# A change to a kernel

A Trainium2 kernel in raw Bass. Each change is traced through the code before it is run; then its result is given, and at the end why.

## The inputs

From the reference program:

~~~python
D_MODEL = 1024
BATCH = 1
SEQ = 512
DEPTH = 2
GRID_W = 64
D_MIX = D_MODEL
ATTN_WIDTH = D_MIX // 2
SSD_WIDTH = D_MIX - ATTN_WIDTH
HEAD_DIM = 64
N_Q_HEADS = ATTN_WIDTH // HEAD_DIM
N_KV_HEADS = 2
KV_WIDTH = N_KV_HEADS * HEAD_DIM
Q_BLOCK = 128
ROPE_THETA = 10000.0
ROPE_AXIS_DIM = HEAD_DIM // 2
SSD_HEAD_DIM = 64
SSD_HEADS = SSD_WIDTH // SSD_HEAD_DIM
SSD_GROUPS = 2
D_STATE = 128
D_CONV = 5
CONV_PAD = D_CONV // 2
CHUNK = 128
CONV_CH = SSD_WIDTH + 2 * SSD_GROUPS * D_STATE
DT_MIN = 0.001
DT_MAX = 0.1
D_IN_PROJ = ATTN_WIDTH + 2 * KV_WIDTH + SSD_WIDTH + CONV_CH + 2 * SSD_HEADS
D_FF = -(-8 * D_MODEL // (3 * 256)) * 256
EPS = 1e-6
DEPTH_2 = 1
HG_HEADS = 8
HG_HEAD_DIM = 128
HG_WIDTH = HG_HEADS * HG_HEAD_DIM
HG_CHUNK = 64
LRU_WIDTH = D_MODEL
LRU_HEADS = 8
LRU_HEAD_DIM = LRU_WIDTH // LRU_HEADS
LRU_CONV = 4
LRU_C = 8.0
CONV_WIDTH = D_MODEL
CONV_KERNEL = 31
N_BRANCH = 3
D_FF_2 = 2816
_first_inputs = second_inputs
_narrow_inputs = second_inputs
def setup_inputs(seed=0):
    out = dict(first_inputs(seed))
    for name, value in second_inputs(seed + 1).items():
        if name != "x":
            out[name + "_2"] = value
    return out
def setup_inputs(seed=0):
    import zlib
    import numpy as np
    out = dict(_drawn_inputs(seed))
    spreads = {}
    factors = {'q_norm_w': 8.0,
     'k_norm_w': 8.0,
     'cv_dw_b_2': 3.15,
     'cv_ln_g_2': 5.155,
     'cv_ln_b_2': 5.108}
    for name, (base, spread) in spreads.items():
        noise = np.random.default_rng([zlib.crc32(name.encode()), seed]).standard_normal(out[name].shape)
        drawn = base * np.exp(spread * noise) if base else spread * noise
        out[name] = __import__('jax').numpy.asarray(drawn.astype(out[name].dtype))
    for name, factor in factors.items():
        out[name] = (out[name] * factor).astype(out[name].dtype)
    return out
~~~

## The kernel

This version passes the check below. Parts that the changes do not touch are left out, as marked.

~~~python
import numpy as np
import concourse.bass as bass
from concourse import mybir
F32 = mybir.dt.float32
F32R = mybir.dt.float32r
U8 = mybir.dt.uint8
ALU = mybir.AluOpType
ACT = mybir.ActivationFunctionType
AX = mybir.AxisListType.X
P = 128
T = 512
D = 1024
DT = 8
FT = 22
NH = 8
CH = 4
RAW = 4
SPL = 4
LOOK = 3
SLOT = 1024
HALVES = (slice(0, T // 2), slice(T // 2, T))
LEVELS = (1, 2, 4, 8, 16, 32, 64)
LAST = len(LEVELS) + 2
TAPS = 31
MIX_PART = {"hf": 1024, "hq": 0, "hg": 3072, "ca": 6144, "cb": 7168}
MIX_ORDER = [(what, j + i) for j in range(0, 6, 2) for group in (("hf",), ("hq",), ("hg",), ("ca", "cb")) for i in range(2) for what in group]
MIX_ORDER += [(what, j) for group in (("hf", "hq", "hg"), ("ca", "cb")) for j in (6, 7) for what in group]
IN_ORDER = (4, 0, 10, 11, 12, 13, 14, 15, 1, 2, 3, 16, 17)
TINY = 2.0 ** -63
NORM_FFN = (1, 3, 5, 7)
ADD_FFN = (1, 3, 4, 6)
ADD_SCALE = (1.0, 1.0, 1.0, 1.0, 0.5, 1.0, 0.5)
AFTER_FFN = {2: 0, 5: 1, 6: 2, 8: 3}
AFTER_NORM = {1: 2, 3: 5, 5: 6, 7: 8}
TOKEN_NORM = (0, 2, 6)
GROUP = {
    **dict.fromkeys(["dtT", "vT", "xT", "bT", "zT", "pT"], "turn"),
    **dict.fromkeys(["add", "hadd"], "add"),
    **dict.fromkeys(["xscale", "hscale"], "xscale"),
    **dict.fromkeys(["sum", "hsum", "rmm", "romm", "cmm", "mean"], "ones"),
    **dict.fromkeys(["sq", "hsq", "rsq", "rosq", "csq"], "square"),
    **dict.fromkeys(["root", "hroot", "rroot", "roroot", "croot"], "rooted"),
    **dict.fromkeys(["hlo", "flo", "ylo", "yls"], "xlow"),
    **dict.fromkeys(["hhi", "fhi", "yhi", "yhs"], "xhigh"),
}
def plan():
    s = []
    def fm(name, i, c0, rows=((0, DT),)):
        for r0, nr in rows:
            s.append((name, i, r0, nr, c0, P))
    def tm(name, i, c0):
        for r0 in range(0, DT, 2):
            s.append((name, i, r0, 2, c0, 512))
# ... lines 54 to 67 left out
    def ffn(a, b):
        for j in range(FT):
            fm(a, 0, j * P)
            fm(a, 0, 2816 + j * P)
        for j in range(DT):
            fm(b, 0, j * P, down)
# ... lines 74 to 86 left out
    def branch(x):
        for j in range(8):
            fm(m, 0, 8192 + x * D + j * P)
            fm("w_branch_2", x, j * P)
# ... lines 91 to 113 left out
SIGNALS = (
    "act_bsig act_bt act_ca act_cbsig act_chain act_conv0 act_cv0 act_cvout act_cvsilu act_dexp act_half act_spread "
    "act_ex act_exp act_fk act_ga act_gact act_gelu act_gln act_gm act_gsilu act_gsq act_high act_lx "
    "act_mu act_prs act_own act_pt act_qsilu act_raw act_root5 act_rooted act_silu act_sof act_square act_tanh act_v act_xb0 "
    "act_xhigh act_uhi act_xsilu act_xta act_yv act_yz act_zsilu dve_acc dve_add dve_cen dve_chain dve_conv dve_cscale "
    "dve_cu dve_da dve_dt dve_gd dve_gi dve_goff dve_gs dve_gt dve_gyb dve_hv dve_low dve_low0 act_high0 dve_mask "
    "dve_macc dve_cacc dve_max dve_merge dve_mul dve_nrm dve_own dve_pick dve_runb pe_run dve_rf dve_rf0 "
    "dve_rcs dve_root5 dve_rope dve_ry dve_scale dve_stadd dve_tap dve_ulo dve_w dve_w45 dve_xbt dve_xc dve_xd dve_xlow dve_xscale "
    "dve_xtd pool_ya dve_yl dve_yv dve_yz dve_zout pe_cums pe_dec pe_gates pe_lp pe_off pe_ones pe_pv pe_qk "
    "pe_ro pe_sc pe_half pe_slot pe_st pe_token pe_turn pe_yb pe_yt act_ytc pool_sac pe_far pe_near dve_up dve_tots dve_warm pe_urow "
).split()
TIMES = {
    "row": (("pe", 0.68),), "trow": (("pe", 1.36),), "sum": (("pe", 0.9),), "sumx": (("pe", 0.86),),
    "rmm": (("pe", 0.86),), "swap": (("sp", 1.8),), "kdup": (("sp", 3.0),), "xT": (("pe", 0.45),), "bT": (("pe", 0.45),), "dtT": (("pe", 0.45),),
    "vT": (("pe", 0.45),), "zT": (("pe", 0.45),), "cums": (("pe", 0.6),), "st": (("pe", 0.87),), "sc": (("pe", 0.45),),
    "run": (("pe", 0.9),), "runa": (("dve", 0.75),), "runb": (("dve", 0.75),), "dec": (("pe", 1.0),), "off": (("pe", 0.87),), "yt": (("pe", 1.75),), "ytc": (("act", 0.6),), "yb": (("pe", 0.45),), "qk": (("pe", 1.2),), "pT": (("pe", 0.45),),
    "pv": (("pe", 0.95),), "lp": (("pe", 0.65),), "near": (("pe", 0.45),), "far": (("pe", 0.9),), "ro": (("pe", 2.1),), "romm": (("pe", 0.86),),
    "gates": (("pe", 1.72),), "mean": (("pe", 0.86),), "cmm": (("pe", 0.86),), "macc": (("dve", 0.7),), "cacc": (("dve", 0.7),),
    "high": (("act", 1.04),), "uhi": (("act", 0.71),), "hhi": (("act", 0.62),), "sq": (("act", 0.61),), "root": (("act", 1.4),),
    "silu": (("act", 0.6),), "fhi": (("act", 0.62),), "zsilu": (("act", 0.65),), "conv0": (("act", 0.69),),
    "xsilu": (("act", 0.69),), "raw": (("act", 0.61),), "v": (("act", 1.0),), "rsq": (("act", 0.6),),
    "rroot": (("act", 1.35),), "xta": (("act", 0.75),), "bt": (("act", 0.61),), "ex": (("act", 0.7),),
# ... lines 136 to 158 left out
HANDOVER = 0.2
LOG_EXP = "natural_log_exp_and_others"
FUNCTIONS = {
# ... lines 162 to 166 left out
AHEAD = 1.0
PR_OF = [i % 3 if i < 8 else (3, 4, 2, 0, 1)[(i - 8) % 5] for i in range(4 * NH)]
PR_BEFORE = {i: max(k for k in range(i) if PR_OF[k] == PR_OF[i]) for i in range(4 * NH) if PR_OF[i] in PR_OF[:i]}
TOKEN_BLOCKS = (((0, 0), (1, 0), (2, 0), (3, 0)), ((0, 1), (0, 2), (0, 3), (1, 1)),
                ((1, 2), (1, 3), (2, 1), (3, 1)), ((2, 2), (3, 2), (2, 3), (3, 3)))
class Order:
    def __init__(self):
# ... lines 174 to 176 left out
        self.functions = None
        self.tokens_wait = False
        self.bank, self.after = {}, {}
        self.emptied, self.bank_end, self.held = {b: [] for b in range(8)}, [0.0] * 8, set()
# ... lines 181 to 187 left out
    def add(self, *step):
        group = GROUP.get(step[0], step[0])
        self.count[group] = self.n[step] = self.count.get(group, 0) + 1
        self.steps.append(step)
        t = self.now
        if FUNCTIONS.get(step[0], self.functions) != self.functions:
            self.functions = FUNCTIONS[step[0]]
            self.engine_end["act"] += 1.28
        for engine, us in TIMES.get(step[0], ()):
            t = self.engine_end[engine] = max(t, self.engine_end[engine]) + us
            if engine == "pe":
                self.now = t
            t += HANDOVER
        self.end[step] = t
        return step
    def take(self, key, ring="main"):
        self.run(lambda: any(b not in self.held for b in self.ring[ring]))
        b = min((b for b in self.ring[ring] if b not in self.held), key=lambda b: self.bank_end[b])
        self.held.add(b)
        self.bank[key], self.after[key] = b, self.emptied[b]
    def free(self, key, *evictions):
        b = self.bank[key]
        self.held.discard(b)
        self.emptied[b] = list(evictions)
        self.bank_end[b] = max(self.end[step] for _, step in evictions)
    def load(self):
        if self.next_load < len(self.slots):
            self.add("load", self.next_load)
            self.next_load += 1
    def advance(self, look=LOOK):
        while self.next_split < min(self.next_slot + look, self.used + SPL, len(self.slots)):
            k = self.next_split
            self.next_split += 1
            self.spawn(self.split(k, self.add("high", k)))
    def split(self, k, high):
        yield from self.until(high)
        self.low[k] = self.add("low", k)
        self.load()
    def slot(self, name, i, r0, c0):
        k = self.next_slot
        self.next_slot += 1
        s = self.slots[k]
        assert s[:3] + (s[4],) == (name, i, r0, c0), (s, name, i, r0, c0)
        self.advance()
        self.run(lambda: k in self.low)
        return k
    def release(self):
        self.used += 1
        self.advance()
    def spawn(self, chain):
        self.chains.append([self.now, chain])
    def resume(self, chain):
        got = next(chain[1], "end")
        if got == "end":
            self.chains = [c for c in self.chains if c is not chain]
        else:
            chain[0] = self.end[got] if isinstance(got, tuple) else self.now + got
    def beat(self):
        while any(c[0] <= self.now for c in self.chains):
            self.resume(min(self.chains, key=lambda c: c[0]))
            self.fill(self.now)
        self.fill(self.now)
    def fill(self, time):
        while self.filler and self.engine_end["dve"] <= time + AHEAD:
            got = next(self.filler[0], "end")
            if got == "end":
                self.filler.pop(0)
            elif got == "later":
                return
    def drain(self):
        while self.filler:
            got = next(self.filler[0], "end")
            if got == "end":
                self.filler.pop(0)
            elif got == "later":
                self.now += 0.5
    def run(self, ready=None):
        while self.chains and not (ready and ready()):
            chain = min(self.chains, key=lambda c: c[0])
            if chain[0] > self.now:
                self.fill(chain[0])
                self.now = max(self.now, chain[0])
            self.resume(chain)
    def until(self, *steps):
        while any(self.end.get(s, self.now + 1) > self.now for s in steps):
            yield 0.1
    def added(self, *steps):
        while any(s not in self.n for s in steps):
            yield 0.1
    def room(self, count=1, ring="side"):
        while sum(b not in self.held and self.bank_end[b] <= self.now for b in self.ring[ring]) < count:
            yield 0.1
    def product(self, p, rhs, name, i, c0, rows=((0, DT),)):
        self.rhs[p] = rhs
        self.take(p)
        for r0, nr in rows:
            k = self.slot(name, i, r0, c0)
            for r in range(nr):
                self.slot_of[p, r0 + r] = (k, r, nr)
                self.add("row", p, r0 + r)
                if r == nr - 1:
                    self.release()
                self.beat()
        self.final[p] = k
# ... lines 292 to 322 left out
    def rescale(self, m, p, r0):
        self.run(lambda: ("root", m) in self.n)
        for j in (r0, r0 + 1):
            self.x["scale", m, j] = self.x_now[j]
            self.add("scale", m, j)
        for j in (r0, r0 + 1):
            self.after["hhi", m, j] = (p, r0)
            self.add("hhi", m, j)
        for j in (r0, r0 + 1):
            self.add("hlo", m, j)
    def new_x(self, m, j):
        x = self.x_now[j]
        if m != 8:
            self.x["uhi", m, j] = self.x["ulo", m, j] = x
            self.add("uhi", m, j)
        self.x["sq", m, j] = x
        self.add("sq", m, j)
        if m != 8:
            self.add("ulo", m, j)
        if j > 0 and (m, j) != (8, DT - 1):
            self.add("acc", m, j)
    def sum_ahead(self):
        yield ("acc", 8, DT - 2)
        yield from self.room(2)
        self.take(("sum", 8, 0), "side")
        self.take(("sum", 8, 1), "side")
        self.add("sumx", 8)
    def mean_square(self, m):
        yield from self.until(("acc", m, DT - 1))
        count = 2 if m in (*TOKEN_NORM, 5) else 1
        if m == 5:
            yield 1.6
        yield from self.room(count)
        for t in range(count):
            self.take(("sum", m, t), "side")
        yield self.add("sum", m)
        done = self.add("root", m)
        for t in range(count):
            self.free(("sum", m, t), ("act_rooted", done))
    def spill(self, i):
        self.x["spill", i] = list(self.x_now)
        self.add("spill", i)
    def restore(self, i):
        for j in range(DT):
            self.x_now[j] = self.add("back", i, j)
    def add_to_x(self, a, m, j):
        self.x["add", a, j] = self.x_now[j]
        self.x_now[j] = self.add("add", a, j)
        self.free(("out", a, j), ("dve_add", self.x_now[j]))
        self.new_x(m, j)
        if m == 8 and j == DT - 2:
            self.spawn(self.sum_ahead())
# ... lines 375 to 414 left out
            self.add("hrow", p, r, 1)
            if i == nr - 1:
                self.release()
            self.beat()
        self.spawn(self.last_half(1))
    def last_half(self, h):
        self.add("hadd", h)
        yield self.add("hsq", h)
        yield from self.added(("sumx", 8))
        yield self.add("hsum", h)
        self.add("hroot", h)
        for j in range(DT):
            self.add("hscale", h, j)
            if j % 2:
                self.add("hstore", h, j - 1)
    def rotated(self, l, t):
        self.spawn(self.turned(l, t))
        if t > 0:
            yield from self.until(("rmm", l, t - 1))
# ... lines 434 to 446 left out
    def turned(self, l, t):
        if t > 1:
            yield from self.added(("rope", l, t - 2))
        yield self.add("swap", l, t)
        yield 1.2
        if t > 0:
            yield from self.added(("rope", l, t - 1))
        self.add("rcs", l, t)
# ... lines 455 to 493 left out
    def attention(self, l):
        yield from self.until(("v", l))
        for u in range(NH // 2 * CH):
            yield from self.until(("kdup", l), ("rope", l, 1 + u // 4))
            if u >= 1:
                yield from self.added(("qk", l, u - 1))
            if u >= 2:
                yield from self.until(("exp", l, 2 * u - 3))
            while self.tokens_wait:
                yield 0.1
            self.spawn(self.pair_chunk(l, u))
            yield self.pace
    def conv(self, l, j):
        if j > 0:
            yield from self.added(("conv0", l, j - 1))
        yield self.add("conv0", l, j)
        if j > 0:
            yield from self.added(("conv", l, j - 1))
        done = self.add("conv", l, j)
        self.free(("xbc", l, j), ("dve_conv", done))
        if j % 2:
            yield done
            self.add("xsilu", l, j - 1)
            self.add("xsilu", l, j)
    def to_tokens(self, l):
        yield from self.until(("xsilu", l, 3))
        self.tokens_wait = True
        yield from self.room(2)
        self.tokens_wait = False
        for i in range(2):
            self.take(("xT", l, i), "side")
# ... lines 525 to 539 left out
    def dt_tokens(self, l):
        yield from self.until(("raw", l, 0))
        yield from self.room()
        self.take(("dtT", l), "side")
        yield self.add("dtT", l)
        self.free(("dtT", l), ("dve_dt", self.add("dt", l)))
    def v_tokens(self, l):
        yield from self.until(("raw", l, 1))
        yield from self.room()
        self.take(("vT", l), "side")
        yield self.add("vT", l)
        self.free(("vT", l), ("act_v", self.add("v", l)))
# ... lines 552 to 600 left out
    def ssd_scores(self, l):
        yield from self.until(("xsilu", l, 7))
        for c in range(CH):
            if c > 0:
                yield from self.added(("w", l, c - 1, 1, 1))
            yield from self.room()
            self.take(("sc", l, c), "side")
            yield self.add("sc", l, c)
            self.free(("sc", l, c), ("dve_mask", self.add("mask", l, c)))
# ... lines 610 to 672 left out
        def raw(t, c0):
            self.product(("raw", l, t), ("H", 2 * l), "w_in", l, c0)
            taken(t)
        def taken(t):
            first = {4: ("dtT", l), 5: ("vT", l), 6: ("kdup", l)}.get(t)
            if first:
                self.run(lambda: first in self.n)
            self.free(("raw", l, t), ("act_raw", self.add("raw", l, t)))
# ... lines 681 to 798 left out
    def conv_gate(self, j):
        if j >= 2:
            yield from self.added(("cu", j - 2))
        cbsig = self.add("cbsig", j)
        self.free(("cb", j), ("act_cbsig", cbsig))
        yield cbsig
        self.add("cu", j)
    def lru_in(self, j):
        self.spawn(self.gate_weights(j))
        self.product(("lx", j), ("H", 6), "w_in_mix_2", 0, 4096 + j * P)
        if j >= 2:
            self.run(lambda: ("xbt", j - 2) in self.n)
        self.free(("lx", j), ("act_lx", self.add("lx", j)))
        self.spawn(self.lru(j))
        self.product(("lg", j), ("H", 6), "w_in_mix_2", 0, 5120 + j * P)
        self.spawn(self.lru_gate(j))
    def lru_gate(self, j):
        if j >= 2:
            yield from self.added(("yl", j - 2))
        yield 0.0
        self.free(("lg", j), ("act_gelu", self.add("gelu", j)))
    def gate_weights(self, j):
        yield from self.added(("up", 6, LAST) if j < 2 else ("gates", j - 2))
        self.add("gwload", j)
# ... lines 823 to 876 left out
    def squared(self, j):
        yield 0.6 * j
        if j >= 1:
            yield from self.added(("cen", j - 1))
        if j >= 3:
            yield from self.added(("cacc", j - 2))
        yield self.add("cen", j)
        yield self.add("csq", j)
        if j > 0:
            if j > 1:
                yield from self.added(("cacc", j - 1))
            self.add("cacc", j)
    def third(self, j):
        yield 0.8 * j
        yield self.add("cscale", j)
        if j > 0:
            yield from self.added(("cvsilu", j - 1))
        yield self.add("cvsilu", j)
        yield from self.added(("merge", 1, 7))
        if j > 0:
            yield from self.added(("yls", 2, j - 1))
        yield self.add("yhs", 2, j)
        self.add("yls", 2, j)
    def branch(self, x, j):
        self.product(("bg", x, j), ("H", 6), "w_in_mix_2", 0, 8192 + x * D + j * P)
        self.free(("bg", x, j), ("act_bsig", self.add("bsig", x, j)))
        if x == 0 and j == 0:
            self.run(lambda: ("ylo", 7) in self.n)
        self.product(("br", x, j), ("split", x) if x else ("heads",), "w_branch_2", x, j * P)
        self.spawn(self.merged(x, j))
    def merged(self, x, j):
        yield 0.7
        if j > 0:
            yield from self.added(("merge", x, j - 1))
        self.free(("br", x, j), ("dve_merge", self.add("merge", x, j)))
# ... lines 912 to 928 left out
        def first_gate(j):
            if j >= 2:
                yield from self.added(("far", j - 2))
            yield 0.0
            self.free(("hf", j), ("act_fk", self.add("fk", j)))
            if j >= 6:
                self.spawn(self.recurrences(j))
            elif j % 2:
                self.spawn(self.recurrences(j - 1, j))
        def queries(j):
            yield from self.added(("fk", j))
            self.free(("hq", j), ("act_qsilu", self.add("qsilu", j)))
        def last_gate(j):
            if j >= 2:
                yield from self.added(("ry", j - 2))
            yield 0.0
            self.free(("hg", j), ("act_gsilu", self.add("gsilu", j)))
        def conv_value(j):
            yield 0.0
            self.free(("ca", j), ("act_ca", self.add("ca", j)))
# ... lines 949 to 1009 left out
        for kind, i in (("sq", DT - 2), ("sq", DT - 1), ("acc", DT - 2), ("acc", DT - 1)):
# ... lines 1011 to 1020 left out
def build(nc, xkeep, stream, xin, vecs, consts, masks, limits, rope, hbias, gates, out):
# ... lines 1022 to 1025 left out
    K = 1024
    def sb(name, kib, shape, dt=F32):
        return nc.alloc_sbuf_tensor_at(name, [P] + shape, dt, offset=base + int(kib * K))
    def two_by_two(name, kib):
        flat = sb(name, kib, [4 * T + P])
        x = flat[:, 0:4 * T].rearrange("p (a w b) -> p w a b", a=2, w=2)
        return flat, x[:, 0], x[:, 1]
    X = sb("X", 0, [DT, T])
    WR = sb("WR", 16, [RAW, SLOT])
    WHI = sb("WHI", 32, [SPL, SLOT], F32R)
    WLO = sb("WLO", 48, [SPL, SLOT], F32R)
    CON = sb("CON", 64, [7, P])
    VEC = sb("VEC", 67.5, [nvec])
    MSK = sb("MSK", 71, [len(LEVELS), 64], U8)
    MSF = sb("MSF", 164, [len(LEVELS), 64])
    NEGB = sb("NEGB", 72, [8])
    OML = sb("OML", 72.0625, [8])
    LBV = sb("LBV", 72.125, [8])
    C8 = sb("C8", 72.1875, [8])
    SMT = sb("SMT", 72.25, [4, 8])
    QNS = sb("QNS", 72.5, [2])
    RSC = sb("RSC", 72.5625, [CH])
    W45 = sb("W45", 72.625, [DT])
    ACC = sb("ACC", 204, [T])
    SQF, SQ, HF = two_by_two("SQF", 74)
    RS = sb("RS", 82, [T])
    HHI = sb("HHI", 84, [DT, T], F32R)
    HLO = sb("HLO", 100, [DT, T], F32R)
    YHI = sb("YHI", 116, [DT, T], F32R)
    YLO = sb("YLO", 132, [DT, T], F32R)
    FHI = sb("FHI", 116, [FT, T], F32R)
    FLO = sb("FLO", 160, [FT, T], F32R)
    RQ = sb("RQ", 0, [4, T])
    ROT = sb("ROT", 148, [2, T])
    COS = sb("COS", 152, [T])
    SIN = sb("SIN", 154, [T])
    Z = sb("Z", 156, [CH, T])
    XBC = sb("XBC", 164, [DT, T])
    Q = sb("Q", 180, [4, T])
    KD = sb("KD", 188, [2, T])
    V = sb("V", 192, [CH, P])
    PR = sb("PR", 194, [2, T])
    PT = sb("PT", 198, [2, 2, CH, P])
    NM = sb("NM", 206, [8])
    RSM = sb("RSM", 206.0625, [8])
    RIN = sb("RIN", 206.125, [8])
    DTR = sb("DTR", 206.25, [CH, 16])
    SGB = sb("SGB", 74, [4, T])
    RRS = sb("RRS", 82, [T])
    XST = XBC
    BT = sb("BT", 8, [CH, 256])
    XCD = sb("XCD", 12, [T])
    XCE = sb("XCE", 14, [T])
    MF = sb("MF", 206.5, [2, P])
    MB = sb("MB", 72.75, [2, P])
    STF = sb("STF", 124, [3, T])
    SD = sb("SD", 130, [7, CH, 16])
    STB = sb("STB", 140, [3, T])
    EX = sb("EX", 146, [5, CH, 16])
    DTE = sb("DTE", 147.25, [CH, 16])
    SS = sb("SS", 147.5, [2, 8])
    RUNA = sb("RUNA", 84, [4, T])
    RUNB = sb("RUNB", 148, [4, T])
    LIM = sb("LIM", 82, [4, P])
    DE = sb("DE", 92, [2, 4, 4, P])
    XCF = sb("XCF", 108, [T])
    XCB = sb("XCB", 110, [T])
    YAS = (sb("YA", 112, [T]), sb("YA2", 14, [T]))
    YTS = (sb("YT", 10, [T]), sb("YT2", 12, [T]))
    YBS = (sb("YB", 114, [T]), sb("YB2", 8, [T]))
    FB = sb("FB", 0, [2, T])
    QKF = sb("QKF", 4, [5 * T])
    QB, KB = (QKF[:, i * T:(i + 2) * T].rearrange("p (a b) -> p a b", a=2) for i in (0, 2))
    GB = sb("GB", 12, [2, T])
    YL = sb("YL", 0, [DT, T])
    GHA = sb("GHA", 156, [4, T])
    GHB = sb("GHB", 196, [4, T])
    MLO = sb("MLO", 148, [DT, T], F32R)
    MHI = sb("MHI", 164, [DT, T], F32R)
    CVA = sb("CVA", 148, [2, T])
    WARM = sb("WARM", 116, [T])
    SGA = sb("SGA", 152, [2, T])
    SAC = sb("SAC", 156, [2, CH, P])
    SAD = sb("SAD", 78, [2, CH, 64])
    TT = sb("TT", 160, [2, T])
    HB = sb("HB", 132, [D])
    CU = sb("CU", 164, [DT, T])
    VH = sb("VH", 180, [CH, D])
    MG = sb("MG", 180, [DT, T])
    SOF = sb("SOF", 204, [768])
    LX = sb("LX", 196, [2, T])
    GG = sb("GG", 200, [2, T])
    XBS = (sb("XB", 74, [T]), sb("XB2", 158, [T]))
    GR = sb("GR", 76, [T])
    GI = sb("GI", 78, [T])
    GA = sb("GA", 80, [T])
    GT = sb("GT", 82, [T])
    GM = sb("GM", 156, [T])
    GW = sb("GW", 160, [2, 256])
    LMU = sb("LMU", 204, [T])
    PS = [nc.alloc_psum_tensor(f"PS{i}", [P, 512], F32) for i in range(8)]
    IDN, ONES, BONES, TRIF, TRIB, UP, LOW = (CON[:, i, :] for i in range(7))
    def vec(name, i=0, n=1):
        return VEC[:, at[name] + i:at[name] + i + n]
    S = {name: nc.alloc_semaphore(name) for name in SIGNALS}
    s_head, s_con, s_rope, s_hb, s_out, s_spill, s_lim, s_part, s_keys = (nc.alloc_semaphore(x) for x in ("s_head", "s_con", "s_rope", "s_hb", "s_out", "s_spill", "s_lim", "s_part", "s_keys"))
    s_turn = [nc.alloc_semaphore(f"s_turn{i}") for i in range(2)]
    s_x = [nc.alloc_semaphore(f"s_x{i}") for i in range(DT)]
    s_back = [nc.alloc_semaphore(f"s_back{i}") for i in range(DT)]
    s_gw = [nc.alloc_semaphore(f"s_gw{i}") for i in range(2)]
    s_w = [nc.alloc_semaphore(f"s_w{i}") for i in range(RAW)]
    PRS = (PR[:, 0, :], PR[:, 1, :], SGB[:, 1, :], RQ[:, 3, :], RQ[:, 0, :])
    NORM_COLUMN = (at["nmix", 0], at["nffn", 0], at["nmix", 1], at["nffn", 1], at["fnorm"], at["nf1"], at["nmix2"], at["nf2"], at["nfin"])
# ... lines 1139 to 1141 left out
    def norm_weight(m, j):
        if m == 5:
            return W45[:, j:j + 1]
        return VEC[:, NORM_COLUMN[m] + j:NORM_COLUMN[m] + j + 1]
    def rooted(q, m):
        if m == 5:
            q.wait_ge(S["dve_root5"], 2)
        else:
            q.wait_ge(S["act_rooted"], n["root", m])
    def col(l, name, i=0, count=1):
        return VEC[:, at[name, l] + i:at[name, l] + i + count]
    def slot_tiles(k):
        part = slice(0 if k else 512, o.slots[k][3] * o.slots[k][5])
        return WR[:, k % RAW, part], WHI[:, k % SPL, part], WLO[:, k % SPL, part]
    def weights(k):
        size = o.slots[k][3] * o.slots[k][5]
        hi, lo = WHI[:, k % SPL, 0:size], WLO[:, k % SPL, 0:size]
        return (x.rearrange("p (r c) -> p r c", r=o.slots[k][3]) for x in (hi, lo))
    def totals(j, h):
        if h == 1:
            return FB[:, j % 2, :]
        return TT[:, j % 2, T - 2 * T // h:T - T // h]
    def first_and_last(j, h):
        at_ = j % 2 * T + h
        x = QKF[:, at_:at_ + 2 * (2 * T - h)].rearrange("p (w x) -> p w x", w=2)[:, :, 0:T]
        return x.rearrange("p w (n z) -> p n w z", z=2 * h)[:, :, :, 0:h]
    def heads_by(x, count=8, width=64):
        return x.unsqueeze(2).to_broadcast([P, count, width])
    def by_head(x):
        return x.rearrange("p (h d) -> p h d", h=8)
    def third_gate(j):
        return (GHA if j < 4 else GHB)[:, j % 4, :]
    class Waits:
        def __init__(self, engine):
            self.engine, self.passed = engine, {}
        def wait_ge(self, sem, value):
            if self.passed.get(id(sem), 0) < value:
                self.passed[id(sem)] = value
                self.engine.wait_ge(sem, value)
    def weights_split(q, k):
        q.wait_ge(S["dve_low"], n[o.low[k]])
    def emptied(q, key):
        for signal, step in o.after[key]:
            q.wait_ge(S[signal], n[step])
    def done(q, p):
        q.wait_ge(S["pe_slot"], o.final[p] + 1)
    def done_chunk(q, p, c):
        if c == CH - 1:
            q.wait_ge(S["pe_slot"], o.final[p] + 1)
        else:
            q.wait_ge(S["pe_token"], (CH - 1) * (DT // 2 * o.token[p] + DT // 2 - 1) + c + 1)
    def x_ready(q, made):
        kind, i, *j = made if made[0] != "xload" else (made[0], 0, made[1])
        if kind == "xload":
            q.wait_ge(s_x[j[0]], 16)
        elif kind == "back":
            q.wait_ge(s_back[j[0]], 16 * (i + 1))
        elif kind == "add":
            q.wait_ge(S["dve_add"], n[made])
        else:
            q.wait_ge(S["dve_xscale"], n[made])
    def tensor_engine(e):
        q = Waits(e)
        def transposes(key, sources, ident=IDN):
            out = PS[o.bank[key]]
            emptied(q, key)
            for i, src in enumerate(sources):
                t = e.transpose(out[:, i * P:(i + 1) * P], src, ident)
            return t
# ... lines 1211 to 1213 left out
        for step in o.steps:
# ... lines 1215 to 1274 left out
            elif kind == "sumx":
                m, = a
                q.wait_ge(S["dve_acc"], n["acc", m, DT - 2])
                for h in range(2):
                    emptied(q, ("sum", m, h))
# ... lines 1280 to 1294 left out
                    t.then_inc(S["pe_half"], 1)
                elif h == 1 and i == nr - 1:
                    t.then_inc(S["pe_slot"], 1)
            elif kind == "hsum":
                h, = a
                q.wait_ge(S["act_square"], n["hsq", h])
                e.matmul(PS[o.bank["sum", 8, h]][:, HALVES[h]], ONES, SQ[:, (DT - 1) % 2, HALVES[h]], start=False, stop=True).then_inc(S["pe_ones"], 1)
            elif kind == "sum":
                m, = a
                q.wait_ge(s_con, 32)
                q.wait_ge(S["dve_acc"], n["acc", m, DT - 1])
                emptied(q, ("sum", m, 0))
                if m in TOKEN_NORM:
                    emptied(q, ("sum", m, 1))
                    for c in range(CH):
                        e.matmul(PS[o.bank["sum", m, 1]][:, c:c + 1], ACC[:, c * P:(c + 1) * P], ONES[:, 0:1], start=True, stop=True)
                elif m == 5:
                    emptied(q, ("sum", m, 1))
                    e.matmul(PS[o.bank["sum", m, 1]][:, :], ONES, HF[:, 1, :], start=True, stop=True)
                e.matmul(PS[o.bank["sum", m, 0]][:, :], ONES, ACC[:, :], start=True, stop=True).then_inc(S["pe_ones"], 1)
            elif kind == "rmm":
                l, t = a
                emptied(q, step)
                q.wait_ge(S["act_square"], n["rsq", l, t])
                e.matmul(PS[o.bank[step]][:, :], BONES, SGB[:, 0, :], start=True, stop=True).then_inc(S["pe_ones"], 1)
            elif kind == "dtT" or kind == "vT":
                l, t = a[0], 0 if kind == "dtT" else 1
                q.wait_ge(S["act_raw"], n["raw", l, t])
                transposes(step, [RQ[:, t, c * P:(c + 1) * P] for c in range(CH)]).then_inc(S["pe_turn"], 1)
# ... lines 1324 to 1454 left out
            elif kind == "near":
# ... lines 1456 to 1460 left out
                e.matmul(PS[o.bank["crossa", j]][:, 0:P], kx[:, 0:P], qx[:, P:2 * P], start=True, stop=True)
                e.matmul(PS[o.bank["crossb", j]][:, 2 * P:3 * P], kx[:, 2 * P:3 * P], qx[:, 3 * P:T], start=True, stop=True).then_inc(S["pe_near"], 1)
            elif kind == "far":
                j, = a
                kx, qx = KB[:, j % 2, :], QB[:, j % 2, :]
                q.wait_ge(S["dve_up"], n["up", j, LAST])
                e.matmul(PS[o.bank["crossa", j]][:, P:3 * P], kx[:, 0:P], qx[:, 2 * P:T], start=True, stop=True)
                e.matmul(PS[o.bank["crossb", j]][:, 0:2 * P], kx[:, P:2 * P], qx[:, 2 * P:T], start=True, stop=True).then_inc(S["pe_far"], 1)
            elif kind == "ro":
                j, = a
# ... lines 1471 to 1482 left out
                e.matmul(out[:, 3 * P:T], v[2], SOF[:, 640:768], start=False, stop=False, **kw)
                e.matmul(out[:, 3 * P:T], v[3], SAC[:, j % 2, 3, :], start=False, stop=True, **kw).then_inc(S["pe_ro"], 1)
            elif kind == "romm":
                emptied(q, step)
                q.wait_ge(S["act_square"], n["rosq", a[0]])
                e.matmul(PS[o.bank[step]][:, :], ONES, SQ[:, 0, :], start=True, stop=True).then_inc(S["pe_ones"], 1)
            elif kind == "gates":
                j, = a
# ... lines 1491 to 1496 left out
            elif kind == "mean":
                emptied(q, step)
                q.wait_ge(S["dve_macc"], n["macc", 7])
                e.matmul(PS[o.bank[step]][:, :], ONES, LMU[:, :], start=True, stop=True).then_inc(S["pe_ones"], 1)
            elif kind == "cmm":
                emptied(q, step)
                q.wait_ge(S["dve_cacc"], n["cacc", 7])
                e.matmul(PS[o.bank[step]][:, :], ONES, HF[:, 1, :], start=True, stop=True).then_inc(S["pe_ones"], 1)
    def scalar_engine(e):
        q = Waits(e)
        own = [0]
        def settle(instruction):
            own[0] += 1
            instruction.then_inc(S["act_own"], 1)
            q.wait_ge(S["act_own"], own[0])
        def inverse_root(dst, src, count, eps, signal):
            settle(e.activation(dst, src, ACT.Ln, bias=eps, scale=1.0 / count))
            e.activation(dst, dst, ACT.Exp, scale=-0.5).then_inc(S[signal], 1)
# ... lines 1515 to 1517 left out
        for step in o.steps:
# ... lines 1519 to 1523 left out
            if kind == "high0":
                q.wait_ge(s_part, 16)
                e.copy(WHI[:, 0, 0:512], WR[:, 0, 0:512]).then_inc(S["act_high0"], 1)
            elif kind == "high":
                k, = a
                raw, hi, lo = slot_tiles(k)
                q.wait_ge(s_w[k % RAW], 16 * (k // RAW + 1))
                if k >= SPL:
                    q.wait_ge(S["pe_slot"], k - SPL + 1)
                e.copy(hi, raw).then_inc(S["act_high"], 1)
            elif kind == "uhi":
                m, j = a
# ... lines 1536 to 1539 left out
            elif kind == "sq":
# ... lines 1541 to 1546 left out
                if j >= 2 and m == 5:
                    q.wait_ge(S["dve_acc"], n["acc", m, j - 1])
                elif j >= 3:
                    q.wait_ge(S["dve_acc"], n["acc", m, j - 2])
                if m == 5:
                    e.activation(HF[:, 1, :] if j == 0 else SQ[:, 1, :], X[:, j, :], ACT.Square, scale=VEC[:, NORM_COLUMN[4] + j:NORM_COLUMN[4] + j + 1])
                    dst = ACC[:, :] if j == 0 else SQ[:, 0, :]
                else:
                    dst = ACC[:, :] if j == 0 else SQ[:, j % 2, :]
                e.activation(dst, X[:, j, :], ACT.Square).then_inc(S["act_square"], 1)
            elif kind == "root":
                m, = a
                q.wait_ge(s_con, 32)
                q.wait_ge(S["pe_ones"], n["sum", m])
                total = PS[o.bank["sum", m, 0]][:, :]
                if m == 5:
                    settle(e.activation(ACC[:, :], total, ACT.Ln, bias=vec("eps"), scale=1.0 / D))
                    e.activation(RS[:, :], ACC[:, :], ACT.Exp, scale=-1.0).then_inc(S["act_root5"], 1)
                    settle(e.activation(ACC[:, :], ACC[:, :], ACT.Exp, scale=-0.5))
                    q.wait_ge(S["dve_root5"], 1)
                    settle(e.activation(RS[:, :], RS[:, :], ACT.Ln, bias=vec("eps"), scale=1.0 / D))
                    e.activation(RS[:, :], RS[:, :], ACT.Exp, scale=-0.5).then_inc(S["act_rooted"], 1)
                elif m in TOKEN_NORM:
                    e.activation(RS[:, :], total, ACT.Ln, bias=vec("eps"), scale=1.0 / D)
                    settle(e.activation(RSC[:, :], PS[o.bank["sum", m, 1]][:, 0:CH], ACT.Ln, bias=vec("eps"), scale=1.0 / D))
                    e.activation(RSC[:, :], RSC[:, :], ACT.Exp, scale=-0.5)
                    e.activation(RS[:, :], RS[:, :], ACT.Exp, scale=-0.5).then_inc(S["act_rooted"], 1)
                else:
                    inverse_root(RS[:, :], total, D, vec("eps"), "act_rooted")
            elif kind == "hsq":
                h, = a
                q.wait_ge(S["dve_add"], n["hadd", h])
                q.wait_ge(S["dve_acc"], n["acc", 8, DT - 3])
                e.activation(SQ[:, (DT - 1) % 2, HALVES[h]], X[:, DT - 1, HALVES[h]], ACT.Square).then_inc(S["act_square"], 1)
            elif kind == "hroot":
                h, = a
                q.wait_ge(S["pe_ones"], n["hsum", h])
                q.wait_ge(S["dve_xlow"], n["flo", 3, FT - 1])
                inverse_root(HF[:, 1, HALVES[h]], PS[o.bank["sum", 8, h]][:, HALVES[h]], D, vec("eps"), "act_rooted")
            elif kind == "hhi":
# ... lines 1587 to 1592 left out
                else:
                    q.wait_ge(S["pe_slot"], o.final["raw", m // 2, 1] + 1)
                e.copy(HHI[:, j, :], HF[:, j % 2, :]).then_inc(S["act_xhigh"], 1)
            elif kind == "silu":
                f, j = a
                q.wait_ge(S["dve_gs"], n["gs", f, j])
                e.activation(SQ[:, j % 2, :], SQ[:, j % 2, :], ACT.Silu).then_inc(S["act_silu"], 1)
            elif kind == "fhi":
                f, j = a
                q.wait_ge(S["dve_mul"], n["mul", f, j])
                e.copy(FHI[:, j, :], HF[:, j % 2, :]).then_inc(S["act_xhigh"], 1)
            elif kind == "zsilu":
                l, c = a
# ... lines 1606 to 1618 left out
            elif kind == "raw":
# ... lines 1620 to 1625 left out
                elif t == 6:
                    q.wait_ge(s_keys, 64 * (l + 1))
                e.copy(RQ[:, t % 4, :], PS[o.bank["raw", l, t]][:, :]).then_inc(S["act_raw"], 1)
            elif kind == "v":
                l, = a
# ... lines 1631 to 1635 left out
            elif kind == "rsq":
# ... lines 1637 to 1639 left out
                if t > 0:
                    q.wait_ge(S["pe_ones"], n["rmm", l, t - 1])
                e.activation(SGB[:, 0, :], RQ[:, (2 + t) % 4, :], ACT.Square).then_inc(S["act_square"], 1)
            elif kind == "rroot":
                l, t = a
                if t > 0:
                    q.wait_ge(S["dve_rope"], n["rope", l, t - 1])
                q.wait_ge(S["pe_ones"], n["rmm", l, t])
                inverse_root(RRS[:, :], PS[o.bank["rmm", l, t]][:, :], 64, vec("eps"), "act_rooted")
            elif kind == "xta":
# ... lines 1650 to 1652 left out
                if b == 1:
                    e.copy(XST[:, 1:4, 0:P], got[:, 0:3 * P].rearrange("p (c t) -> p c t", t=P))
                    e.copy(XST[:, 1, P:2 * P], got[:, 3 * P:4 * P]).then_inc(S["act_xta"], 1)
                elif b == 2:
                    e.copy(XST[:, 2:4, P:2 * P], got[:, 0:2 * P].rearrange("p (c t) -> p c t", t=P))
                    e.copy(XST[:, 1, 2 * P:4 * P], got[:, 2 * P:4 * P]).then_inc(S["act_xta"], 1)
                else:
                    e.copy(XST[:, 2:4, 2 * P:4 * P], got[:, :].rearrange("p (c t) -> p c t", t=2 * P)).then_inc(S["act_xta"], 1)
            elif kind == "bt":
                l, h = a
                q.wait_ge(S["pe_turn"], n["bT", l, h])
                e.copy(BT[:, 2 * h:2 * h + 2, :].rearrange("p a b -> p (a b)"), PS[o.bank["bT", l, h]][:, :]).then_inc(S["act_bt"], 1)
            elif kind == "dta":
                l, = a
# ... lines 1667 to 1682 left out
            elif kind == "ytc":
# ... lines 1684 to 1687 left out
                else:
                    q.wait_ge(S["pe_st"], n["st", l, 2, 1])
                e.copy(YTS[c % 2][:, :], PS[o.bank["yt", l, c]][:, :]).then_inc(S["act_ytc"], 1)
            elif kind == "gsq":
                l, c = a
# ... lines 1693 to 1795 left out
            elif kind == "rosq":
                j, = a
                q.wait_ge(S["pe_ro"], n["ro", j])
                if j > 0:
                    q.wait_ge(S["pe_ones"], n["romm", j - 1])
                e.activation(SQ[:, 0, :], PS[o.bank["ro", j]][:, :], ACT.Square).then_inc(S["act_square"], 1)
            elif kind == "roroot":
                j, = a
                q.wait_ge(S["pe_ones"], n["romm", j])
                if j > 0:
                    q.wait_ge(S["dve_ry"], n["ry", j - 1])
                inverse_root(RS[:, :], PS[o.bank["romm", j]][:, :], P, vec("eps"), "act_rooted")
            elif kind == "yhi":
                j, = a
                q.wait_ge(S["dve_ry"], n["ry", j])
                e.copy(YHI[:, j, :], HF[:, 0, :]).then_inc(S["act_xhigh"], 1)
            elif kind == "cv0":
                j, = a
# ... lines 1814 to 1818 left out
            elif kind == "cvout":
                j, = a
                q.wait_ge(S["dve_tap"], n["tap", j, TAPS - 1])
                e.copy(CU[:, j, :], CVA[:, j % 2, :]).then_inc(S["act_cvout"], 1)
            elif kind == "lx":
                j, = a
# ... lines 1825 to 1873 left out
            elif kind == "yhs":
# ... lines 1875 to 1883 left out
                else:
                    src = MG[:, j, :]
                    q.wait_ge(S["dve_merge"], n["merge", 2, j])
                e.copy(MHI[:, j, :] if x == 3 else YHI[:, j, :], src).then_inc(S["act_xhigh"], 1)
            elif kind == "mu":
                q.wait_ge(S["pe_ones"], n["mean",])
                q.wait_ge(S["dve_yl"], n["yl", 7])
                e.activation(LMU[:, :], PS[o.bank["mean",]][:, :], ACT.Copy, scale=1.0 / D).then_inc(S["act_mu"], 1)
            elif kind == "csq":
                j, = a
                q.wait_ge(S["dve_cen"], n["cen", j])
                if j >= 3:
                    q.wait_ge(S["dve_cacc"], n["cacc", j - 2])
                e.activation(SQ[:, j % 2, :] if j else HF[:, 1, :], CU[:, j, :], ACT.Square).then_inc(S["act_square"], 1)
            elif kind == "croot":
                q.wait_ge(S["pe_ones"], n["cmm",])
                inverse_root(RS[:, :], PS[o.bank["cmm",]][:, :], D, vec("eps5"), "act_rooted")
            elif kind == "cvsilu":
# ... lines 1902 to 1904 left out
    def vector_engine(e):
# ... lines 1906 to 1908 left out
        def settle(instruction):
            own[0] += 1
            instruction.then_inc(S["dve_own"], 1)
            q.wait_ge(S["dve_own"], own[0])
        q.wait_ge(s_head, 16)
        for step in o.steps:
            kind, *a = step
            if kind == "low0":
                q.wait_ge(S["act_high0"], 1)
                e.tensor_tensor(WLO[:, 0, 0:512], WR[:, 0, 0:512], WHI[:, 0, 0:512].bitcast(F32), ALU.subtract).then_inc(S["dve_low0"], 1)
            elif kind == "low":
                k, = a
                raw, hi, lo = slot_tiles(k)
                q.wait_ge(S["act_high"], n["high", k])
                e.tensor_tensor(lo, raw, hi.bitcast(F32), ALU.subtract).then_inc(S["dve_low"], 1)
            elif kind == "w45":
                e.tensor_tensor(W45[:, :], VEC[:, NORM_COLUMN[4]:NORM_COLUMN[4] + DT], VEC[:, NORM_COLUMN[5]:NORM_COLUMN[5] + DT],
                                ALU.mult).then_inc(S["dve_w45"], 1)
            elif kind == "ulo":
# ... lines 1928 to 1932 left out
                e.scalar_tensor_tensor(HLO[:, j, :], X[:, j, :], norm_weight(m, j), HHI[:, j, :].bitcast(F32), ALU.mult,
                                       ALU.subtract).then_inc(S["dve_ulo"], 1)
            elif kind == "acc":
                m, j = a
                q.wait_ge(S["act_square"], n["sq", m, j])
                if j > 1:
                    q.wait_ge(S["dve_acc"], n["acc", m, j - 1])
                if m == 5:
                    e.tensor_tensor(HF[:, 1, :], HF[:, 1, :], SQ[:, 1, :], ALU.add)
                    e.tensor_tensor(ACC[:, :], ACC[:, :], SQ[:, 0, :], ALU.add).then_inc(S["dve_acc"], 1)
                else:
                    e.tensor_tensor(ACC[:, :], ACC[:, :], SQ[:, j % 2, :], ALU.add).then_inc(S["dve_acc"], 1)
            elif kind == "root" and a[0] == 5:
                q.wait_ge(S["act_root5"], 1)
                e.tensor_tensor(RS[:, :], RS[:, :], PS[o.bank["sum", 5, 1]][:, :], ALU.mult).then_inc(S["dve_root5"], 1)
                q.wait_ge(S["act_rooted"], n[step])
                e.tensor_tensor(RS[:, :], RS[:, :], ACC[:, :], ALU.mult).then_inc(S["dve_root5"], 1)
            elif kind == "scale":
                m, j = a
                q.wait_ge(S["act_rooted"], n["root", m])
                x_ready(q, o.x[step])
                if j >= 2:
# ... lines 1955 to 1965 left out
            elif kind == "hlo":
                m, j = a
                q.wait_ge(S["act_xhigh"], n["hhi", m, j])
                e.tensor_tensor(HLO[:, j, :], HF[:, j % 2, :], HHI[:, j, :].bitcast(F32), ALU.subtract).then_inc(S["dve_xlow"], 1)
            elif kind == "gs":
                f, j = a
# ... lines 1972 to 1983 left out
            elif kind == "flo":
                f, j = a
                q.wait_ge(S["act_xhigh"], n["fhi", f, j])
                e.tensor_tensor(FLO[:, j, :], HF[:, j % 2, :], FHI[:, j, :].bitcast(F32), ALU.subtract).then_inc(S["dve_xlow"], 1)
            elif kind == "add":
                g, j = a
# ... lines 1990 to 2022 left out
            elif kind == "qns":
                l, = a
                q.wait_ge(s_con, 32)
                settle(e.tensor_scalar(QNS[:, :], col(l, "qn", 0, 2), 0.125, None, ALU.mult))
            elif kind == "conv":
# ... lines 2028 to 2148 left out
            elif kind == "goff":
                l, c, d = a
                YA, YB = YAS[c % 2], YBS[c % 2]
# ... lines 2152 to 2157 left out
            elif kind == "gyb":
                l, c = a
                YA = YAS[c % 2]
# ... lines 2161 to 2164 left out
            elif kind == "zout":
                l, c = a
                YA = YAS[c % 2]
# ... lines 2168 to 2296 left out
            elif kind == "xbt":
                j, = a
                q.wait_ge(S["act_xb0"], n["xb0", j])
                XB = XBS[j % 2]
# ... lines 2301 to 2367 left out
    def gpsimd_engine(e):
        q = Waits(e)
        for step in o.steps:
# ... lines 2371 to 2387 left out
            elif kind == "ya":
                l, c = a
                YA = YAS[c % 2]
# ... lines 2391 to 2469 left out
PAIRED = np.concatenate([np.arange(16) + k for k in (0, 32, 16, 48)])
# ... lines 2471 to 2485 left out
    row = (np.arange(T) // 64).astype(np.float32)
# ... lines 2487 to 2493 left out
def kernel(**inputs):
# ... lines 2495 to 2509 left out
    def put(key, v):
        v = v.reshape(-1, P).T
        vecs[:, at[key]:at[key] + v.shape[1]] = v
    def rows(key, v):
        v = v.reshape(1, -1)
        vecs[:, at[key]:at[key] + v.shape[1]] = np.broadcast_to(v, (P, v.shape[1]))
# ... lines 2516 to 2542 left out
    for name, v in (("stream", stream), ("xin", xin), ("vecs", vecs), ("consts", consts), ("masks", masks), ("limits", limits),
                    ("rope", rope), ("hbias", hbias), ("gates", gates)):
        arrays[f"in_{name}"] = v
        args.append(nc.dram_tensor(f"in_{name}", v.shape, _mybir.dt.from_np(v.dtype), kind="ExternalInput").ap())
    out = nc.dram_tensor("out_0", (P, DT * T), _mybir.dt.float32, kind="ExternalOutput").ap()
    xkeep = nc.dram_tensor("xkeep", (P, DT * T), _mybir.dt.float32, kind="Internal").ap()
# ... lines 2549 to 2553 left out
~~~

## The check

Each version is built for the chip and then run in the instruction-level simulator with its race detector on. The run must end, and the outputs must be finite and agree with the reference within bounds. A version can fail by a data race, a semaphore race, a deadlock, NaN or inf, wrong values, a read of memory that it has not written, or a refusal by the build. The simulator fills memory that was never written with NaN and refuses most reads of bytes that still belong to an earlier tile. The race detector takes semaphore waits and drains, with what follows from them, as order. Queue order serves between TensorE's matmuls and transposes, except in the row-tile case below; on another engine it does not order a compute instruction's write after an earlier compute instruction's read, whatever the distance. It also counts as data races, when nothing orders them, two engines on one PSUM bank and 32-partition quadrant, reads included; two matmuls from different row tiles of one tiling mode into one bank and quadrant; and two Pool instructions in which different Q7 cores both read or both write the same 16 partitions, the cores being counted from each operand's start partition. A wait on an engine's compute instruction covers its earlier compute instructions. Most reads of SBUF or PSUM bytes last written under another tensor's name are refused, padding included.

## Change 1, to the kernel above

~~~diff
--- before.py
+++ after.py
@@ -38,7 +38,8 @@
     **dict.fromkeys(["add", "hadd"], "add"),
     **dict.fromkeys(["xscale", "hscale"], "xscale"),
     **dict.fromkeys(["sum", "hsum", "rmm", "romm", "cmm", "mean"], "ones"),
-    **dict.fromkeys(["sq", "hsq", "rsq", "rosq", "csq"], "square"),
+    **dict.fromkeys(["acc", "slo"], "acc"),
+    **dict.fromkeys(["shi", "sq", "hsq", "rsq", "rosq", "csq"], "square"),
     **dict.fromkeys(["root", "hroot", "rroot", "roroot", "croot"], "rooted"),
     **dict.fromkeys(["hlo", "flo", "ylo", "yls"], "xlow"),
     **dict.fromkeys(["hhi", "fhi", "yhi", "yhs"], "xhigh"),
@@ -123,7 +124,7 @@
     "pe_ro pe_sc pe_half pe_slot pe_st pe_token pe_turn pe_yb pe_yt act_ytc pool_sac pe_far pe_near dve_up dve_tots dve_warm pe_urow "
 ).split()
 TIMES = {
-    "row": (("pe", 0.68),), "trow": (("pe", 1.36),), "sum": (("pe", 0.9),), "sumx": (("pe", 0.86),),
+    "row": (("pe", 0.68),), "trow": (("pe", 1.36),), "sum": (("pe", 0.47),), "shi": (("act", 0.62),), "slo": (("dve", 0.7),), "sumx": (("pe", 0.86),),
     "rmm": (("pe", 0.86),), "swap": (("sp", 1.8),), "kdup": (("sp", 3.0),), "xT": (("pe", 0.45),), "bT": (("pe", 0.45),), "dtT": (("pe", 0.45),),
     "vT": (("pe", 0.45),), "zT": (("pe", 0.45),), "cums": (("pe", 0.6),), "st": (("pe", 0.87),), "sc": (("pe", 0.45),),
     "run": (("pe", 0.9),), "runa": (("dve", 0.75),), "runb": (("dve", 0.75),), "dec": (("pe", 1.0),), "off": (("pe", 0.87),), "yt": (("pe", 1.75),), "ytc": (("act", 0.6),), "yb": (("pe", 0.45),), "qk": (("pe", 1.2),), "pT": (("pe", 0.45),),
@@ -350,6 +351,8 @@
     def mean_square(self, m):
         yield from self.until(("acc", m, DT - 1))
         count = 2 if m in (*TOKEN_NORM, 5) else 1
+        yield self.add("shi", m)
+        yield self.add("slo", m)
         if m == 5:
             yield 1.6
         yield from self.room(count)
@@ -421,6 +424,8 @@
         self.add("hadd", h)
         yield self.add("hsq", h)
         yield from self.added(("sumx", 8))
+        if h == 0:
+            yield 2.5
         yield self.add("hsum", h)
         self.add("hroot", h)
         for j in range(DT):
@@ -1048,6 +1053,9 @@
     W45 = sb("W45", 72.625, [DT])
     ACC = sb("ACC", 204, [T])
     SQF, SQ, HF = two_by_two("SQF", 74)
+    SQH = sb("SQH", 74, [T], F32R)
+    SQL = sb("SQL", 76, [T], F32R)
+    ONR = sb("ONR", 206.75, [P], F32R)
     RS = sb("RS", 82, [T])
     HHI = sb("HHI", 84, [DT, T], F32R)
     HLO = sb("HLO", 100, [DT, T], F32R)
@@ -1301,8 +1309,7 @@
                 e.matmul(PS[o.bank["sum", 8, h]][:, HALVES[h]], ONES, SQ[:, (DT - 1) % 2, HALVES[h]], start=False, stop=True).then_inc(S["pe_ones"], 1)
             elif kind == "sum":
                 m, = a
-                q.wait_ge(s_con, 32)
-                q.wait_ge(S["dve_acc"], n["acc", m, DT - 1])
+                q.wait_ge(S["dve_acc"], n["slo", m])
                 emptied(q, ("sum", m, 0))
                 if m in TOKEN_NORM:
                     emptied(q, ("sum", m, 1))
@@ -1311,7 +1318,8 @@
                 elif m == 5:
                     emptied(q, ("sum", m, 1))
                     e.matmul(PS[o.bank["sum", m, 1]][:, :], ONES, HF[:, 1, :], start=True, stop=True)
-                e.matmul(PS[o.bank["sum", m, 0]][:, :], ONES, ACC[:, :], start=True, stop=True).then_inc(S["pe_ones"], 1)
+                e.matmul(PS[o.bank["sum", m, 0]][:, :], ONR[:, :], SQH[:, :], start=True, stop=False)
+                e.matmul(PS[o.bank["sum", m, 0]][:, :], ONR[:, :], SQL[:, :], start=False, stop=True).then_inc(S["pe_ones"], 1)
             elif kind == "rmm":
                 l, t = a
                 emptied(q, step)
@@ -1573,6 +1581,13 @@
                     e.activation(RS[:, :], RS[:, :], ACT.Exp, scale=-0.5).then_inc(S["act_rooted"], 1)
                 else:
                     inverse_root(RS[:, :], total, D, vec("eps"), "act_rooted")
+            elif kind == "shi":
+                m, = a
+                if m == 0:
+                    q.wait_ge(s_con, 32)
+                    e.copy(ONR[:, :], ONES)
+                q.wait_ge(S["dve_acc"], n["acc", m, DT - 1])
+                e.copy(SQH[:, :], ACC[:, :]).then_inc(S["act_square"], 1)
             elif kind == "hsq":
                 h, = a
                 q.wait_ge(S["dve_add"], n["hadd", h])
@@ -1942,6 +1957,10 @@
                     e.tensor_tensor(ACC[:, :], ACC[:, :], SQ[:, 0, :], ALU.add).then_inc(S["dve_acc"], 1)
                 else:
                     e.tensor_tensor(ACC[:, :], ACC[:, :], SQ[:, j % 2, :], ALU.add).then_inc(S["dve_acc"], 1)
+            elif kind == "slo":
+                m, = a
+                q.wait_ge(S["act_square"], n["shi", m])
+                e.tensor_tensor(SQL[:, :], ACC[:, :], SQH[:, :].bitcast(F32), ALU.subtract).then_inc(S["dve_acc"], 1)
             elif kind == "root" and a[0] == 5:
                 q.wait_ge(S["act_root5"], 1)
                 e.tensor_tensor(RS[:, :], RS[:, :], PS[o.bank["sum", 5, 1]][:, :], ALU.mult).then_inc(S["dve_root5"], 1)
~~~

### Trace

1. The hunks, in order.
 - GROUP: "acc" and the new "slo" share the count "acc"; the new "shi" joins "square".
 - TIMES: "sum" 0.47, "shi" on act, "slo" on dve. This only shapes the planned order and the choice of PSUM banks.
 - mean_square: adds ("shi", m) and ("slo", m) before the banks are taken.
 - last_half: half 0 pauses 2.5 before its hsum.
 - build: SQH at 74 KiB and SQL at 76 KiB, each [T] F32R (2 KiB); ONR at 206.75 KiB, [P] F32R (512 B).
 - PE "sum": the s_con wait goes, the dve_acc wait moves to slo, and the fp32 product ONES x ACC becomes ONR x SQH plus ONR x SQL.
 - ACT "shi": at m = 0 copies ONES to ONR; always copies ACC to SQH and increments act_square.
 - DVE "slo": SQL = ACC - SQH, and increments dve_acc.

2. Do the semaphore counts still match? `self.count[group] = self.n[step]` numbers steps in list order, and each engine walks the same list. "acc" and "slo" both run on DVE and each increments dve_acc once. For m = 0 the accs j = 1..7 give 1..7 and slo gives 8; the next norm's first acc is 9. At m = 5, acc issues two adds with one increment, as counted. "shi" is on ACT with "sq" and the other square steps, one increment each. The `dve_acc` waits in "sq" use n[...] and never constants, so the shift is absorbed. This closes at the shared numbering.

3. Where do SQH and SQL lie? two_by_two makes a flat buffer at 74 KiB viewed as (a w b), w = 0 for SQ and w = 1 for HF. SQ[:, 0] is 74..76, HF[:, 0] is 76..78, SQ[:, 1] is 78..80, HF[:, 1] is 80..82. So SQH covers SQ[:, 0] and SQL covers HF[:, 0]. At m = 5 the second sum in HF[:, 1] is untouched.

4. Can shi overwrite SQ[:, 0] while acc still reads it? The last even acc is j = 6 (every acc for m = 5). `q.wait_ge(S["dve_acc"], n["acc", m, DT - 1])` covers DVE through acc 7, so both cases are ordered.

5. Can slo overwrite HF[:, 0] under an earlier ACT read, such as fhi's copy of HF[:, j % 2] at j = 20? slo waits `S["act_square"], n["shi", m]`, and a wait on an engine's compute instruction covers its earlier compute instructions. The fhi copies precede shi on ACT. Its earlier DVE readers, such as flo, also precede acc 7, on which shi waited, so slo's wait carries them too. Closed.

6. Is the reuse after the sum ordered? root waits `S["pe_ones"], n["sum", m]`, incremented by the second of the new matmuls. PE matmuls complete in program order according to the Trainium skill's page "TensorE: Matmul & The Clock Gate", so SQH is covered too. scale waits act_rooted before it writes HF. root at m = 5 overwrites ACC only after the same pe_ones wait, behind which lies slo's read of ACC. Closed for the printed users.

7. Does dropping s_con on PE leave ONES unordered? TOKEN_NORM still reads `ONES[:, 0:1]`. ACT waits `q.wait_ge(s_con, 32)` before copying ONR at m = 0; shi follows, slo waits on shi, PE waits on slo. The chain reaches the load. The ONR copy has no increment of its own, but shi's SQH copy behind it on ACT does, and the wait on that covers it.

8. Are the operands legal and the sum right? Both new matmuls have F32R on both sides, 128 by 512, one bank, start=True then start=False, stop=True. SQH is written through an F32R output and SQL likewise. The first clears the bits, the second adds. High plus low restores ACC closely and the ones are exact. slo reads SQH through its own name by bitcast. Closed.

9. last_half: half 0 now issues its hsum later, though still before half 1's. They write different banks (`"sum", 8, h`), read different halves of SQ, and hroot waits n["hsum", h], whatever the order. Each chain still adds hsum before its own hroot. No cycle appears.

10. Who owns the bytes of ONR? ONR starts at 206.75 * 1024 = 211712 and ends at 212224 (207.25 KiB). Its neighbours: DTR at 206.25, 4 * 16 * 4 = 256 B, ends at 206.5, clear. MF at 206.5, 2 * 128 * 4 = 1024 B, covers 211456..212480. ONR lies wholly inside MF, from MF's float 64 to float 191. SOF at 204 with 768 floats covers 208896..211968, so it holds ONR's first 256 B as well. The end of 207.25 KiB is below 208, so space itself is no issue.

11. Is ONR written again after such a clobber? The only write is under `if m == 0`. All later sums, m = 1, 2, 3, 5, 6 and 7, read `ONR[:, :]` as stationary operand. ONR must therefore survive the whole kernel.

12. Are the overlapping tensors written in between? MF's writer is in omitted lines; the printed ssd_scores adds "mask" for every chunk and frees the score bank with it, which fits MF and MB as its targets, but that line is not shown. SOF is firmer: the printed "ro" step reads `SOF[:, 640:768]`. Float 640 is byte 208896 + 2560 = 211456 and the end is 211968, so floats 704..767 are ONR's floats 0..63. Those must be written under the name SOF before ro, or the passing version would read foreign bytes. ro belongs to the mixing block fed by ("H", 6), and norm 7 (`at["nf2"]`) comes after that block. Sum 7 then reads ONR with its first 64 columns last written as SOF.

13. Could it be a race instead? Sum 7 waits on slo, behind acc 7 of that norm, far behind ro on the same PE queue; the SOF writes are ordered before ro. The SOF write comes long after sum 6 with product results between. If MF is written by mask after sc on PE, which follows sum 0, that too is ordered on both sides. The writes are thus ordered, and what remains is a read of bytes belonging to another tensor. With MF it would strike already at sum 1, before any output.

14. Weighing. Counts, SQH, SQL, the removed wait and the reordering all close. ONR sits inside MF and overlaps SOF, is written once, and is read through norm 7. The SOF overlap rests on printed lines and holds on every schedule; the MF one probably meets it sooner. If the name rule did not catch it, the sums would be wrong values, but the rule refuses the read first. The forecast is a refused read of another tile's bytes at a sum after norm 0.

Verdict before the run: it reads memory that it has not written, or goes out of bounds (chance of passing: 4 in 100).

### Result

The version read memory that it had not written, or went out of bounds.

~~~text
RuntimeError: Attempt to read data for sbuf tensor ONR_69 (id: 26) accessed memory that's potentially conflicting with
  - MF_97 (line 1033, 
~~~

## Trying a fix

Step 10 found it: `ONR` occupies 206.75 to 207.25 KiB inside `MF`, the `MF_97` of the message, where line 1033 precedes the cut. Moving `ONR` to 71.5 also clears `SOF`; `MSK` ends at 71.4375, and `NEGB` starts at 72.

~~~diff
--- before.py
+++ after.py
@@ -1056,5 +1056,5 @@
     SQH = sb("SQH", 74, [T], F32R)
     SQL = sb("SQL", 76, [T], F32R)
-    ONR = sb("ONR", 206.75, [P], F32R)
+    ONR = sb("ONR", 71.5, [P], F32R)
     RS = sb("RS", 82, [T])
     HHI = sb("HHI", 84, [DT, T], F32R)
~~~

`ONR` needs 512 bytes and fills 71.5 to 72 KiB, between `MSK` and `NEGB`, so no printed tensor writes it after norm 0. Counts and waits stay as they were. The remaining risks are a left-out use of that gap and a fault hidden behind the stopped run, such as a left-out step that touches `SQ` or `HF` while the sum reads `SQH` and `SQL`. The printed waits make that unlikely. Chance of passing: 88 in 100.

The patched version passed the check.

The run confirms that `ONR` at 71.5 KiB passes, and with it the rest of the change. It does not show which step wrote `MF`, nor was the patched version run on a chip. The patch cures the fault: `ONR` now lies clear of both `MF` and `SOF`, no wait is added, and nothing of the change is given up.

## Why change 1 failed

The deciding rule is the check's: most reads of SBUF or PSUM bytes last written under another tensor's name are refused, and the sum's read of `ONR` is such a read. `ONR` is filled once, under `if m == 0`, and must hold until the last sum that reads it. Which step writes over it first is not printed; the "mask" step is likely.

Before the change the sums took `ONES`, which lies inside `CON` at 64 to 67.5 KiB, away from `MF` and `SOF`.

A chip would be harmed too (not run): by the code's addresses the ones become MF's data, and before sum 7 SOF's in the first 64 columns, and each later sum of squares formed with `ONR` is weighted by them.

The trace in hindsight. The forecast was right. Steps 10 and 11 decided it and hold: the byte ranges, then the single write and the later reads. On the doubt left in steps 12 and 14, whether `MF` is met before `SOF`, the message names `MF` as the first entry of its list, but it is cut there and does not say at which sum the run stopped. Its writer in step 12 was a guess over left-out lines, and the message does not name that step. The second overlap, `SOF` over ONR's first 256 bytes, is real by the addresses, but the printed part of the message does not name it; the patched version does not have it.

To carry over. When a change adds a constant that is written once and read to the end in a hand-placed SBUF map, compare its byte range with every tensor that may be written there between its write and its last read, not only with those live at its first use.
